# A change to a kernel

A Trainium2 kernel in Tile. Each change is traced through the code before it is run; then its result is given, and at the end why.

## The inputs

From the reference program:

~~~python
D_MODEL = 1024
BATCH = 1
SEQ = 256
DEPTH = 2
GRID_W = 64
CTX_LEN = 256
N_BRANCH = 4
BRANCH_W = 512
LRU_W = 512
LRU_BLOCKS = 8
LRU_BW = LRU_W // LRU_BLOCKS
LRU_CONV = 4
LRU_C = 8.0
GQA_HQ = 8
GQA_HKV = 2
GQA_DH = 64
WINDOW = 128
ATT_BLOCK = 128
MLA_H = 8
MLA_RQ = 384
MLA_RKV = 256
MLA_DN = 64
MLA_DR = 32
MLA_DV = 64
RET_H = 4
RET_DK = 128
RET_DV = 128
RET_CHUNK = 128
FF = 2816
ROPE_BASE = 10000.0
LN_EPS = 1e-5
MASK_VALUE = -1e30
DN_ALPHA = (2 * DEPTH) ** 0.25
DN_BETA = (8 * DEPTH) ** -0.25
IN_SIZES = (LRU_W, LRU_W, GQA_HQ * GQA_DH, GQA_HKV * GQA_DH, GQA_HKV * GQA_DH, MLA_RQ, MLA_RKV, MLA_DR, RET_H * RET_DK, RET_H * RET_DK, RET_H * RET_DV, RET_H * RET_DV, N_BRANCH * D_MODEL)
IN_COLS = sum(IN_SIZES)
kernel_name = 'hybrid_gated_parallel_diffusion_block'
~~~

The reference program's inputs, by name, type and shape:

~~~text
x: float32 [1, 256, 1024]
c: float32 [1, 1024]
ctx: float32 [1, 256, 1024]
c_ctx: float32 [1024]
w_mod: float32 [2, 1024, 9216]
b_mod: float32 [2, 9216]
ln_g: float32 [2, 3, 1024]
ln_b: float32 [2, 3, 1024]
ffn_w_in: float32 [2, 2, 1024, 5632]
ffn_w_out: float32 [2, 2, 2816, 1024]
w_in: float32 [2, 1024, 8608]
lru_conv_w: float32 [2, 4, 512]
lru_conv_b: float32 [2, 512]
lru_w_a: float32 [2, 2, 8, 64, 64]
lru_b_a: float32 [2, 2, 512]
lru_w_x: float32 [2, 2, 8, 64, 64]
lru_b_x: float32 [2, 2, 512]
lru_lambda: float32 [2, 2, 512]
gqa_sink: float32 [2, 8]
mla_q_norm: float32 [2, 384]
mla_kv_norm: float32 [2, 256]
mla_w_uq: float32 [2, 384, 768]
mla_w_ukv: float32 [2, 256, 1024]
ret_decay: float32 [2, 2, 4]
ret_gn_g: float32 [2, 512]
w_branch: float32 [2, 4, 512, 1024]
w_out: float32 [2, 1024, 1024]
~~~

## The kernel

This version passes the check below. Parts that the changes do not touch are left out, as marked.

~~~python
from contextlib import ExitStack
import numpy as np
import concourse.bass as bass
import concourse.tile as tile
from concourse import mybir
from concourse._compat import with_exitstack
F32 = mybir.dt.float32
F32R = mybir.dt.float32r
I32 = mybir.dt.int32
AF = mybir.ActivationFunctionType
ALU = mybir.AluOpType
AX = mybir.AxisListType
PSUM = bass.MemoryType.PSUM
D = 1024
KD = 8
L = 256
T = 512
DEPTH = 2
FF = 2816
KF = FF // 128
EPS = 1e-5
ALPHA = (2 * DEPTH) ** 0.25
LAT = slice(0, L)
CTX = slice(L, T)
OFF = {}
_o = 0
for _n, _s in (("ax", 512), ("ay", 512), ("bq", 512), ("bk", 128), ("bv", 128), ("cq", 384), ("ckv", 256),
               ("ckr", 32), ("dq", 512), ("dk", 512), ("dv", 512), ("dg", 512), ("gt", 4096)):
    OFF[_n] = _o
    _o += _s
PP = {}
_o = 0
for _n, _s in (("b_mod", 72), ("ln_g", 24), ("ln_b", 24), ("conv_w", 16), ("conv_b", 4), ("b_a", 8), ("b_x", 8),
               ("lam", 8), ("qn", 3), ("kvn", 2), ("gn", 4), ("sink", 8), ("dec", 8)):
    PP[_n] = (_o, _s)
    _o += _s
NPP = _o
CC = {}
# ... lines 39 to 43 left out
NCC = _o
# ... lines 45 to 62 left out
    def put(name, a):
        o, s = CC[name]
        c[:, o:o + s] = a
# ... lines 66 to 88 left out
class Kernel:
    def __init__(self, ctx, tc, ins, out, dbg=None):
        self.ctx, self.tc, self.nc, self.ins, self.out = ctx, tc, tc.nc, ins, out
        self.dbg = dbg or {}
        self.uid = 0
        self.lab = ""
        self.modq, self.every, self.tick = None, 1, 0
    def name(self, s):
        self.uid += 1
        return f"{self.lab}.{s}_{self.uid}"
    def dump(self, key, ap):
        if key in self.dbg:
            self.nc.gpsimd.dma_start(out=self.dbg[key], in_=ap)
    def pool(self, name, bufs, **kw):
        return self.ctx.enter_context(self.tc.tile_pool(name=name, bufs=bufs, **kw))
    def tmp(self, n=T):
        t = self.p_g.tile([128, T], F32, tag="tmp", bufs=5, name=self.name("tmp"))
        return t[:, :n] if n != T else t
    def sa(self, n):
        t = self.p_tmp.tile([128, T], F32, tag="sa", bufs=3, name=self.name("sa"))
        return t[:, :n] if n != T else t
    def ht(self, s=0):
        return self.p_tmp.tile([128, L], F32, tag=f"h{s}", bufs=5, name=self.name("ht"))
    def acc(self):
        return self.ps.tile([128, T], F32, tag="acc", bufs=4, name=self.name("acc"))
    def ps_s(self):
        return self.ps.tile([128, T], F32, tag="s", bufs=2, name=self.name("pss"))
    def ps_t(self):
        return self.ps.tile([128, T], F32, tag="t", bufs=2, name=self.name("pst"))
    def load_w(self, src, view, splits=None):
# ... lines 119 to 121 left out
        raw = self.p_w.tile([128, 1024], F32, tag="raw", bufs=self.raw_bufs, name=self.name("raw"))
        nc.sync.dma_start(out=raw[:, :n].rearrange("p (a b) -> p a b", b=b), in_=src)
        hi = self.p_w.tile([128, 1024], F32R, tag="hi", bufs=self.hi_bufs, name=self.name("hi"))
        lo = self.p_w.tile([128, 1024], F32R, tag="lo", bufs=self.hi_bufs, name=self.name("lo"))
# ... lines 126 to 133 left out
    def load_cols(self, w, k0, nk, c0, nc_):
        src = w[k0 * 128:(k0 + nk) * 128, c0:c0 + nc_].rearrange("(k p) c -> p k c", p=128)
        hi, lo = self.load_w(src, (nk, nc_))
        return (hi[:, :nk * nc_].rearrange("p (k c) -> p k c", c=nc_),
                lo[:, :nk * nc_].rearrange("p (k c) -> p k c", c=nc_))
    def mm3(self, out, wh, wl, xh, xl, start, stop):
        mm = self.nc.tensor.matmul
        mm(out, wh, xh, start=start, stop=False)
        mm(out, wh, xl, start=False, stop=False)
        mm(out, wl, xh, start=False, stop=stop)
    def gemm_cols(self, w, kt, c0, ncols, xh, xl, tok, evac, first=False, last=False):
        nb = (ncols + 127) // 128
        both = tok.stop == T
        halves = [(0, LAT), (1, CTX)]
        b0 = 0
        while b0 < nb:
            wide = 1 if last and both and kt > 8 and nb - b0 <= 2 else 2
            cw = min(128 * wide, ncols - b0 * 128)
            ku = 4 if wide == 2 else 8
            blocks = [(i, min(128, cw - i * 128)) for i in range((cw + 127) // 128)]
            staged = both and ((first and b0 == 0) or (last and b0 + wide >= nb))
            accs = [self.acc() for _ in blocks]
            accs2 = [self.acc() for _ in blocks] if staged and last else accs
# ... lines 157 to 180 left out
            else:
                for (i, m), a in zip(blocks, accs):
                    evac(b0 + i, a, (0, 1) if both else (0,))
            b0 += wide
    def split(self, src, hi, lo):
        self.nc.scalar.copy(out=hi, in_=src)
        self.nc.vector.tensor_tensor(out=lo, in0=src, in1=hi.bitcast(F32), op=ALU.subtract)
    def rsqrt(self, v, new):
        nc = self.nc
        y, t = new(), new()
        nc.vector.tensor_scalar(out=y.bitcast(I32), in0=v.bitcast(I32), scalar1=-0.5, scalar2=1597463007.0,
                                op0=ALU.mult, op1=ALU.add)
        nc.vector.tensor_scalar(out=v, in0=v, scalar1=-0.5, scalar2=None, op0=ALU.mult)
        for _ in range(3):
            nc.vector.tensor_tensor(out=t, in0=y, in1=y, op=ALU.mult)
            nc.vector.tensor_tensor(out=t, in0=t, in1=v, op=ALU.mult)
            nc.vector.scalar_tensor_tensor(out=y, in0=t, scalar=1.5, in1=y, op0=ALU.add, op1=ALU.mult)
        return y
    def setup(self):
        nc = self.nc
        self.raw_bufs, self.hi_bufs = 3, 4
        self.p_c = self.pool("consts", 1)
        self.p_x = self.pool("x", 1)
        self.p_w = self.pool("w", 3)
        self.p_tmp = self.pool("tmp", 5)
        self.ps = self.pool("ps", 2, space=PSUM)
        c = self.p_c.tile([128, 128], F32, name="ident")
        nc.gpsimd.dma_start(out=c, in_=self.ins["cc"][:, 0:128])
        self.ident = c
        self.pp = []
        for l in range(DEPTH):
            t = self.p_c.tile([128, NPP], F32, name=f"pp{l}")
            nc.gpsimd.dma_start(out=t, in_=self.ins["pp"][l])
            self.pp.append({k: t[:, o:o + s] for k, (o, s) in PP.items()})
        onesd = self.p_c.tile([128, 128], F32, name="onesd")
        nc.vector.memset(onesd, 1.0 / D)
        self.onesd = onesd
        self.R = [self.p_x.tile([128, T], F32, name=f"R{d}") for d in range(KD)]
        self.xh = [self.p_x.tile([128, T], F32R, name=f"xh{d}") for d in range(KD)]
        self.xl = [self.p_x.tile([128, T], F32R, name=f"xl{d}") for d in range(KD)]
        self.p_d = self.pool("spill", 1, space=bass.MemoryType.DRAM)
        self.mod = [self.p_c.tile([128, 9, KD, 2], F32, name=f"mod{l}") for l in range(DEPTH)]
        ct = self.p_c.tile([128, KD, 2], F32, name="ct")
        nc.gpsimd.dma_start(out=ct, in_=self.ins["cT"])
        self.s32 = self.p_c.tile([128, KD, 32], F32, name="s32")
        nc.vector.memset(self.s32, 0.0)
        nc.scalar.activation(out=self.s32[:, :, 0:2], in_=ct, func=AF.Silu)
    def softplus_neg(self, out, x, n):
        nc = self.nc
        sm = lambda nm: self.p_c.tile([128, n], F32, name=self.name(nm))
        ab, z, u, u2, p = sm("ab"), sm("z"), sm("u"), sm("u2"), sm("p")
        nc.vector.tensor_scalar(out=ab, in0=x, scalar1=-1.0, scalar2=None, op0=ALU.mult)
        nc.vector.tensor_tensor(out=ab, in0=ab, in1=x, op=ALU.min)
        nc.scalar.activation(out=z, in_=ab, func=AF.Exp)
        nc.vector.tensor_scalar(out=u, in0=z, scalar1=2.0, scalar2=None, op0=ALU.add)
        nc.vector.reciprocal(out=u, in_=u)
        nc.vector.tensor_tensor(out=u, in0=u, in1=z, op=ALU.mult)
        nc.vector.tensor_tensor(out=u2, in0=u, in1=u, op=ALU.mult)
        nc.vector.memset(p, 2.0 / 17)
        for k in (15, 13, 11, 9, 7, 5, 3, 1):
            nc.vector.tensor_tensor(out=p, in0=p, in1=u2, op=ALU.mult)
            nc.vector.tensor_scalar(out=p, in0=p, scalar1=2.0 / k, scalar2=None, op0=ALU.add)
        nc.vector.tensor_tensor(out=p, in0=p, in1=u, op=ALU.mult)
        nc.vector.tensor_scalar(out=out, in0=x, scalar1=-1.0, scalar2=0.0, op0=ALU.mult, op1=ALU.max)
        nc.vector.tensor_tensor(out=out, in0=out, in1=p, op=ALU.add)
    def small(self, n, nm):
        return self.p_c.tile([128, n], F32, name=self.name(nm))
    def derived(self):
        nc = self.nc
        self.dv = []
        for l in range(DEPTH):
            pp = self.pp[l]
            x = self.small(16, "spx")
            nc.vector.tensor_copy(out=x[:, 0:8], in_=pp["lam"])
            nc.vector.tensor_copy(out=x[:, 8:16], in_=pp["dec"])
            sp = self.small(16, "sp")
            self.softplus_neg(sp, x, 16)
            c2 = self.small(8, "c2")
            nc.vector.tensor_scalar(out=c2, in0=sp[:, 0:8], scalar1=-2.0, scalar2=None, op0=ALU.mult)
            lg = self.small(8, "lg")
            nc.vector.tensor_scalar(out=lg, in0=sp[:, 8:16], scalar1=-1.0, scalar2=None, op0=ALU.mult)
            hba = self.small(16, "hb")
            nc.vector.tensor_scalar(out=hba[:, 0:8], in0=pp["b_a"], scalar1=0.5, scalar2=None, op0=ALU.mult)
            nc.vector.tensor_scalar(out=hba[:, 8:16], in0=pp["b_x"], scalar1=0.5, scalar2=None, op0=ALU.mult)
            gn = self.small(4, "gnh")
            nc.vector.tensor_scalar(out=gn, in0=pp["gn"], scalar1=0.5, scalar2=None, op0=ALU.mult)
            ns = self.small(8, "nsink")
            nc.vector.tensor_scalar(out=ns, in0=pp["sink"], scalar1=-1.0, scalar2=None, op0=ALU.mult)
            self.dv.append({"c2": c2, "lg": lg, "hba": hba[:, 0:8], "hbx": hba[:, 8:16], "gn": gn, "nsink": ns})
    def mod_steps(self, l, k):
        nc = self.nc
        acc = self.ps_t()
        for kk in range(KD):
            raw = self.p_w.tile([128, 1024], F32, tag="raw", bufs=self.raw_bufs, name=self.name("mraw"))
            nc.sync.dma_start(out=raw, in_=self.ins["w_mod"][l, kk * 128:(kk + 1) * 128, k * D:(k + 1) * D])
            for c in range(4):
                nc.tensor.matmul(acc[32 * c:32 * c + 32, 0:256], self.s32[:, kk, :], raw[:, 256 * c:256 * c + 256],
                                 start=kk == 0, stop=kk == KD - 1, tile_position=(0, 32 * c))
            if kk < KD - 1:
                yield
        row = self.ht()
        nc.vector.tensor_copy(out=row, in_=acc[:, 0:256])
        pt = self.ps_t()
        for j in range(2):
            nc.tensor.transpose(pt[:, j * 128:(j + 1) * 128], row[:, j * 128:(j + 1) * 128], self.ident)
        for j in range(2):
            src = pt[:, j * 128:(j + 1) * 128].rearrange("p (c i) -> p c i", i=32)[:, :, 0:2]
            b = self.pp[l]["b_mod"][:, k * 8:(k + 1) * 8].rearrange("p (c j) -> p c j", j=2)[:, :, j:j + 1]
            dst = self.mod[l][:, k].rearrange("p (c j) i -> p c j i", j=2)[:, :, j, :]
            nc.vector.tensor_tensor(out=dst, in0=src, in1=b.to_broadcast([128, 4, 2]), op=ALU.add)
        yield
    def mod_queue(self, chunks, every):
        def steps():
            for c in chunks:
                yield from self.mod_steps(*c)
        self.modq, self.every, self.tick = steps(), every, 0
    def pump(self):
        self.tick += 1
        if self.modq is not None and self.tick % self.every == 0:
            if next(self.modq, 1) == 1:
                self.modq = None
    def mod_drain(self):
        if self.modq is not None:
            for _ in self.modq:
                pass
        self.modq = None
    def gate_scalar(self, l, k, f):
        g = self.p_c.tile([128, KD, 2], F32, name=self.name("g"))
        self.nc.vector.tensor_scalar(out=g, in0=self.mod[l][:, k], scalar1=f, scalar2=None, op0=ALU.mult)
        return g
    def affine(self, l, ks, kb, lnl=None, lni=None):
        nc = self.nc
        A = self.p_c.tile([128, KD, 2], F32, name=self.name("A"))
# ... lines 314 to 316 left out
        B = self.p_c.tile([128, KD, 2], F32, name=self.name("B"))
# ... lines 318 to 323 left out
    def modulate(self, d, n, AB, s):
        A, B = AB
        tok = slice(s * L, s * L + L)
        h = self.ht(s)
        self.nc.scalar.activation(out=h, in_=n[:, tok], func=AF.Identity, scale=A[:, d, s:s + 1], bias=B[:, d, s:s + 1])
        self.split(h, self.xh[d][:, tok], self.xl[d][:, tok])
    def residual(self, d, acc, G, streams):
        for s in streams:
            sl = slice(s * L, s * L + L)
            self.nc.vector.scalar_tensor_tensor(out=self.R[d][:, sl], in0=acc[:, sl], scalar=G[:, d, s:s + 1],
                                                in1=self.R[d][:, sl], op0=ALU.mult, op1=ALU.add)
    def ln_begin(self):
        self.ln = {}
    def ln_add(self, d, streams):
        nc, st = self.nc, self.ln
        if d == 0:
            st["sq"] = self.p_tmp.tile([128, T], F32, tag="ssq", bufs=1, name=self.name("ssq"))
            st["sr"] = self.p_tmp.tile([128, T], F32, tag="ssr", bufs=1, name=self.name("ssr"))
        for s in streams:
            tok = slice(s * L, s * L + L)
            r = self.R[d][:, tok]
            if d == 0:
                nc.scalar.activation(out=st["sq"][:, tok], in_=r, func=AF.Square)
                nc.gpsimd.tensor_copy(out=st["sr"][:, tok], in_=r)
                continue
            sq = self.ht(s)
            nc.scalar.activation(out=sq, in_=r, func=AF.Square)
            if d < KD - 1:
                nc.gpsimd.tensor_tensor(out=st["sq"][:, tok], in0=st["sq"][:, tok], in1=sq, op=ALU.add)
                nc.gpsimd.tensor_tensor(out=st["sr"][:, tok], in0=st["sr"][:, tok], in1=r, op=ALU.add)
            else:
                ps = self.ps_s()
                st[s] = pm, pq = ps[:, 0:L], ps[:, L:T]
                nc.tensor.matmul(pm, self.onesd, st["sr"][:, tok], start=True, stop=False)
                nc.tensor.matmul(pm, self.onesd, r, start=False, stop=True)
                nc.tensor.matmul(pq, self.onesd, st["sq"][:, tok], start=True, stop=False)
                nc.tensor.matmul(pq, self.onesd, sq, start=False, stop=True)
    def ln_end(self, s, AB, gb, out=None):
        nc, st = self.nc, self.ln
# ... lines 363 to 366 left out
        v = new()
        nc.scalar.activation(out=v, in_=pm, func=AF.Square)
        nc.vector.scalar_tensor_tensor(out=v, in0=pq, scalar=EPS, in1=v, op0=ALU.add, op1=ALU.subtract)
        rs = self.rsqrt(v, new)
        for d in range(KD):
# ... lines 372 to 375 left out
            if out is None:
                A, B = AB
                nc.gpsimd.tensor_scalar(out=r, in0=t, scalar1=g[:, d:d + 1], scalar2=b[:, d:d + 1],
                                        op0=ALU.mult, op1=ALU.add)
                h = new()
                nc.scalar.activation(out=h, in_=t, func=AF.Identity, scale=A[:, d, s:s + 1], bias=B[:, d, s:s + 1])
                self.split(h, self.xh[d][:, tok], self.xl[d][:, tok])
            else:
# ... lines 384 to 386 left out
    def ln_scalars(self, l, i, f):
        g = self.small(KD, "lng")
        b = self.small(KD, "lnb")
        self.nc.vector.tensor_scalar(out=g, in0=self.pp[l]["ln_g"][:, i * 8:(i + 1) * 8], scalar1=f, scalar2=None, op0=ALU.mult)
        self.nc.vector.tensor_scalar(out=b, in0=self.pp[l]["ln_b"][:, i * 8:(i + 1) * 8], scalar1=f, scalar2=None, op0=ALU.mult)
        return g, b
    def ffn(self, l, f, gate, streams, after):
        self.lab = f"ffn{l}{f}"
        nc = self.nc
        tok = slice(0, T if len(streams) == 2 else L)
        n = tok.stop
        w1, w2 = self.ins["ffn_w_in"][l, f], self.ins["ffn_w_out"][l, f]
        with self.tc.tile_pool(name=self.name("ffn"), bufs=1) as ph:
            hh = [ph.tile([128, T], F32R, name=self.name("hh")) for _ in range(KF)]
            hl = [ph.tile([128, T], F32R, name=self.name("hl")) for _ in range(KF)]
            for jp in range(KF // 2):
                sa = {}
                def ev_a(i, a, _s):
                    s = self.sa(n)
                    nc.scalar.activation(out=s, in_=a[:, tok], func=AF.Silu)
                    sa[i] = s
                def ev_b(i, a, _s):
                    j = jp * 2 + i
                    nc.vector.tensor_tensor(out=sa[i], in0=sa[i], in1=a[:, tok], op=ALU.mult)
                    self.split(sa[i], hh[j][:, tok], hl[j][:, tok])
                self.gemm_cols(w1, KD, jp * 256, 256, self.xh, self.xl, tok, ev_a, first=jp == 0)
                self.gemm_cols(w1, KD, FF + jp * 256, 256, self.xh, self.xl, tok, ev_b, first=jp == 0)
            G = gate()
            self.ln_begin()
            def ev_y(d, a, ss):
                self.residual(d, a, G, ss)
                self.ln_add(d, ss)
                if d == KD - 1:
                    after(ss[0])
            self.gemm_cols(w2, KF, 0, D, hh, hl, tok, ev_y, last=True)
    def g(self, dt=F32):
        return self.p_g.tile([128, T], dt, tag="g", bufs=self.g_bufs, name=self.name("g"))
    def mixer(self, l, after):
        nc = self.nc
        self.l = l
        self.both = l < DEPTH - 1
        self.streams = (0, 1) if self.both else (0,)
        self.tq = slice(0, T if self.both else L)
        self.g_bufs = 22
        with self.tc.tile_pool(name=self.name("mix"), bufs=1) as self.p_g:
            c = self.p_g.tile([128, NCC - 128], F32, name=self.name("cc"))
            nc.gpsimd.dma_start(out=c, in_=self.ins["cc"][:, 128:])
            self.cst = {k: c[:, o - 128:o - 128 + s] for k, (o, s) in CC.items() if k != "ident"}
            self.ones = self.p_g.tile([128, 128], F32, name=self.name("ones"))
            self.nc.vector.memset(self.ones, 1.0)
            self.onesh = self.p_g.tile([128, 128], F32, name=self.name("onesh"))
            self.nc.vector.memset(self.onesh, 1.0 / 128)
            self.win = self.ins["w_in"][l]
            n = self.tq.stop
            xd = [self.p_d.tile([128, n], F32, name=self.name("xd")) for _ in range(KD)]
            for d in range(KD):
                self.nc.gpsimd.dma_start(out=xd[d], in_=self.R[d][:, self.tq])
            self.M = self.R
            self.merged = False
            self.gqa_in()
            self.lru_in()
            out_b = self.gqa()
            self.mla_in()
            self.lru()
            self.lru_out()
            self.merge(1, out_b)
            out_c = self.mla()
            self.merge(0, self.xa)
            out_d = self.ret()
            self.merge(2, out_c)
            self.merge(3, out_d)
            self.finish(xd, after)
    def finish(self, xd, after):
        self.lab = "finish"
        l, tq = self.l, self.tq
# ... lines 462 to 466 left out
        G = self.gate_scalar(l, 5, 0.5)
        self.ln_begin()
        def ev(d, a, ss):
            self.residual(d, a, G, ss)
            self.ln_add(d, ss)
            if d == KD - 1:
                after(ss[0])
        self.gemm_cols(self.ins["w_out"][l], KD, 0, D, mh, ml, tq, ev, last=True)
    def proj(self, name, ncols, tok, evac, off=0, first=False):
        self.gemm_cols(self.win, KD, OFF[name] + off, ncols, self.xh, self.xl, tok, evac, first=first)
    def lru_in(self):
        self.lab = "lru_in"
        nc = self.nc
        pp = self.pp[self.l]
        self.xa = [None] * 4
        def ev(c, a, _s):
            x = self.g()
            self.xa[c] = x
            w = lambda j: pp["conv_w"][:, c * 4 + j:c * 4 + j + 1]
            nc.scalar.activation(out=x, in_=a, func=AF.Identity, scale=w(2), bias=pp["conv_b"][:, c:c + 1])
            a2 = a.rearrange("p (s t) -> p s t", s=2)
            x2 = x.rearrange("p (s t) -> p s t", s=2)
            for j, sh in ((0, -2), (1, -1), (3, 1)):
                o = slice(max(0, -sh), L - max(0, sh))
                i = slice(max(0, sh), L - max(0, -sh))
                nc.vector.scalar_tensor_tensor(out=x2[:, :, o], in0=a2[:, :, i], scalar=w(j), in1=x2[:, :, o],
                                               op0=ALU.mult, op1=ALU.add)
        self.proj("ax", 512, slice(0, T), ev)
    def lru(self):
        self.lab = "lru"
        nc = self.nc
        dv = self.dv[self.l]
        for c in range(4):
            gw = self.g().rearrange("p (d i c) -> p d i c", d=2, i=2)
            nc.gpsimd.dma_start(out=gw, in_=self.ins["lru_g"][self.l, :, c])
            x = self.xa[c]
            h = []
            for d in range(2):
                i = d * 4 + c
                sc = lambda k: dv[k][:, i:i + 1]
                t = self.g()
                ti = self.g()
                rc = self.g()
                pa = self.ps_t()
                nc.tensor.matmul(pa, gw[:, d, 0], x, start=True, stop=True)
                nc.scalar.activation(out=t, in_=pa, func=AF.Tanh, scale=0.5, bias=sc("hba"))
                px = self.ps_t()
                nc.tensor.matmul(px, gw[:, d, 1], x, start=True, stop=True)
                nc.scalar.activation(out=ti, in_=px, func=AF.Tanh, scale=0.5, bias=sc("hbx"))
                nc.scalar.activation(out=t, in_=t, func=AF.Tanh, scale=sc("c2"), bias=sc("c2"))
                nc.gpsimd.tensor_scalar(out=rc, in0=t, scalar1=-1.0, scalar2=1.0, op0=ALU.mult, op1=ALU.add)
                nc.vector.reciprocal(out=rc, in_=rc)
                nc.scalar.activation(out=t, in_=t, func=AF.Sqrt, scale=-1.0)
                nc.vector.scalar_tensor_tensor(out=ti, in0=ti, scalar=1.0, in1=x, op0=ALU.add, op1=ALU.mult)
                nc.gpsimd.tensor_tensor(out=t, in0=t, in1=rc, op=ALU.mult)
                nc.vector.tensor_tensor(out=ti, in0=ti, in1=t, op=ALU.mult)
                nc.gpsimd.tensor_scalar(out=rc, in0=rc, scalar1=2.0, scalar2=-1.0, op0=ALU.mult, op1=ALU.add)
                rv = slice(None) if d == 0 else slice(None, None, -1)
                cx, lt = (lambda z: z[:, CTX][:, rv]), (lambda z: z[:, LAT][:, rv])
                end = T - 1 if d == 0 else L
                nc.vector.tensor_tensor_scan(out=cx(t), data0=cx(rc), data1=cx(ti), initial=0.0,
                                             op0=ALU.mult, op1=ALU.add)
                nc.vector.tensor_tensor_scan(out=lt(t), data0=lt(rc), data1=lt(ti), initial=t[:, end:end + 1],
                                             op0=ALU.mult, op1=ALU.add)
                h.append(t)
            nc.gpsimd.tensor_tensor(out=x[:, self.tq], in0=h[0][:, self.tq], in1=h[1][:, self.tq], op=ALU.add)
    def lru_out(self):
        self.lab = "lru_out"
        nc = self.nc
        tq = self.tq
        def ev(c, a, _s):
            y = self.tmp(tq.stop)
            nc.scalar.activation(out=y, in_=a[:, tq], func=AF.Gelu_apprx_tanh)
            nc.gpsimd.tensor_tensor(out=self.xa[c][:, tq], in0=self.xa[c][:, tq], in1=y, op=ALU.mult)
        self.proj("ay", 512, tq, ev)
    def rope_shuffle(self, x, kind, nf, rows=slice(0, 128)):
        nc = self.nc
        t, u = self.ht(0), self.ht(1)
        xl = x[:, LAT]
        nc.vector.stream_shuffle(out=t, in_=xl, mask=[i ^ nf for i in range(32)])
        nc.gpsimd.tensor_tensor(out=u, in0=xl, in1=self.cst[kind + "cos"], op=ALU.mult)
        nc.vector.tensor_tensor(out=t, in0=t, in1=self.cst[kind + "sin"], op=ALU.mult)
        nc.vector.tensor_tensor(out=xl, in0=t, in1=u, op=ALU.add)
    def rope_perm(self, x):
        nc = self.nc
        p = self.ps_t()[:, LAT]
        u, t = self.ht(0), self.ht(1)
        xl = x[:, LAT]
        nc.tensor.matmul(p, self.cst["perm"], xl, start=True, stop=True)
        nc.gpsimd.tensor_tensor(out=u, in0=xl, in1=self.cst["rcos"], op=ALU.mult)
        nc.vector.tensor_tensor(out=t, in0=p, in1=self.cst["rsin"], op=ALU.mult)
        nc.vector.tensor_tensor(out=xl, in0=t, in1=u, op=ALU.add)
    def attend(self, scores, nk, scale, PT, j, nq, sink=None, mask=None):
# ... lines 560 to 565 left out
        st = self.p_tmp.tile([128, 8], F32, tag="st", bufs=8, name=self.name("st"))
        nc.vector.tensor_reduce(out=st[:, 0:1], in_=s, axis=AX.X, op=ALU.max)
        if sink is None:
            nc.vector.tensor_scalar(out=st[:, 1:2], in0=st[:, 0:1], scalar1=-scale, scalar2=None, op0=ALU.mult)
        else:
            nc.vector.tensor_scalar(out=st[:, 1:2], in0=st[:, 0:1], scalar1=-scale, scalar2=sink[1],
                                    op0=ALU.mult, op1=ALU.min)
        p = self.tmp(nk)
        nc.scalar.activation(out=p, in_=s, func=AF.Exp, scale=scale, bias=st[:, 1:2], accum_out=st[:, 2:3])
        den = st[:, 2:3]
        if sink is not None:
            nc.scalar.activation(out=st[:, 3:4], in_=st[:, 1:2], func=AF.Exp, bias=sink[0])
            nc.vector.tensor_tensor(out=st[:, 4:5], in0=st[:, 2:3], in1=st[:, 3:4], op=ALU.add)
            den = st[:, 4:5]
        nc.vector.reciprocal(out=st[:, 5:6], in_=den)
        nc.vector.tensor_scalar(out=p, in0=p, scalar1=st[:, 5:6], scalar2=None, op0=ALU.mult)
        nt = nk // 128
        pt = self.ps_t()
        for k in range(nt):
            nc.tensor.transpose(pt[:, k * 128:(k + 1) * 128], p[:, k * 128:(k + 1) * 128], self.ident)
        nc.scalar.copy(out=PT[:, :nt, j * 128:(j + 1) * 128], in_=pt[:, :nk].rearrange("p (k q) -> p k q", q=128))
    def pv_pair(self, PTs, V, kts, out, cols):
        nc = self.nc
        o = self.ps_t()[:, :256]
        for i, kt in enumerate(kts):
            for h in range(2):
                nc.tensor.matmul(o[64 * h:64 * h + 64, :], V(h, kt), PTs[h][:, i, :],
                                 start=i == 0, stop=i == len(kts) - 1, tile_position=(0, 64 * h))
        nc.vector.tensor_copy(out=out[:, cols], in_=o)
    def heads(self, qk, V, scale, out, sinks=None, window=False):
        nc = self.nc
        for s in self.streams:
            kts = [0, 1, 2, 3] if s == 0 else [2, 3]
            PTs = []
            for h in range(2):
                q, k = qk(h)
                PT = self.p_g.tile([128, 4, 256], F32, tag="PT", bufs=2, name=self.name("PT"))
                keys = slice(0, T) if s == 0 else CTX
                for j in range(2):
                    def sc(ps, q=q, k=k, j=j):
                        nc.tensor.matmul(ps, q[:, s * L + j * 128:s * L + (j + 1) * 128], k[:, keys],
                                         start=True, stop=True)
                    mask = None
                    if window and s == 0:
                        mb = self.cst["maskb"][:, j * 128:(j + 1) * 128]
                        mask = (slice(128, 256) if j == 0 else slice(0, 128), mb)
                    self.attend(sc, 512 if s == 0 else 256, scale, PT, j, 256, sinks(h) if sinks else None, mask)
                PTs.append(PT)
            self.pv_pair(PTs, V, kts, out, LAT if s == 0 else CTX)
    def gqa_in(self):
        self.lab = "gqa_in"
        nc = self.nc
        tq = self.tq
        self.gq = [None] * 4
        def ev_q(i, a, _s):
            t = self.g()
            nc.scalar.copy(out=t[:, tq], in_=a[:, tq])
            self.rope_shuffle(t, "g", 16)
            self.gq[i] = t
        self.proj("bq", 512, tq, ev_q, first=True)
        r = {}
        def ev_kv(i, a, _s):
            t = self.g()
            nc.scalar.copy(out=t, in_=a)
            if i == 0:
                self.rope_shuffle(t, "g", 16)
            r[i] = t
# ... lines 633 to 638 left out
        for k in range(4):
            nc.tensor.transpose(pt[:, k * 128:(k + 1) * 128], r[1][:, k * 128:(k + 1) * 128], self.ident)
        v = self.g()
        nc.scalar.copy(out=v, in_=pt)
        self.gv = v
    def gqa(self):
        self.lab = "gqa"
        outs = []
        pp, dv = self.pp[self.l], self.dv[self.l]
        for i in range(4):
            g = i // 2
            o = self.g()
            def qk(h):
                rows = slice(64 * h, 64 * h + 64)
                return self.gq[i][rows], self.gk[0 if g == h else 1][rows]
            self.heads(qk, lambda h, kt: self.gv[:, kt * 128 + g * 64:kt * 128 + g * 64 + 64], 64 ** -0.5, o,
                       sinks=lambda h: (pp["sink"][:, 2 * i + h:2 * i + h + 1], dv["nsink"][:, 2 * i + h:2 * i + h + 1]),
                       window=True)
            outs.append(o)
        return outs
    def rms(self, ps_sum, n, ncol):
        v = self.tmp(ncol)
        self.nc.vector.tensor_scalar(out=v, in0=ps_sum, scalar1=1.0 / n, scalar2=EPS, op0=ALU.mult, op1=ALU.add)
        return self.rsqrt(v, lambda: self.tmp(ncol))
    def rms_norm(self, raw, gam, tok):
        nc = self.nc
        n = tok.stop
        ps = self.ps_t()[:, :n]
        for i, x in enumerate(raw):
            sq = self.tmp(n)
            nc.scalar.activation(out=sq, in_=x[:, tok], func=AF.Square)
            nc.tensor.matmul(ps, self.ones, sq, start=i == 0, stop=i == len(raw) - 1)
        rs = self.rms(ps, 128 * len(raw), n)
        hi, lo = [], []
        for i, x in enumerate(raw):
# ... lines 674 to 676 left out
            self.split(x[:, tok], h[:, tok], lw[:, tok])
            hi.append(h)
            lo.append(lw)
        return hi, lo
    def mla_in(self):
        self.lab = "mla_in"
        nc = self.nc
        tq, full = self.tq, slice(0, T)
        ckv, cq = [], []
        def ev(lst, tok):
            def f(i, a, _s):
                t = self.g()
                nc.scalar.copy(out=t[:, tok], in_=a[:, tok])
                lst.append(t)
            return f
        self.proj("ckv", 256, full, ev(ckv, full))
        src = self.win[:, OFF["ckr"]:OFF["ckr"] + 32].rearrange("(k p) c -> p k c", p=128)
        rep = lambda t: t[:, 0:1024].rearrange("p (k r c) -> p k r c", k=8, r=4)
        sp = [((lambda t: t[:, 0:256].rearrange("p (k c) -> p k c", c=32)),
               (lambda t, r=r: rep(t)[:, :, r])) for r in range(4)]
        hi, lo = self.load_w(src, (8, 32), sp)
        a = self.acc()
        for k in range(KD):
# ... lines 700 to 708 left out
    def mla(self):
        self.lab = "mla"
        nc = self.nc
        tq, full = self.tq, slice(0, T)
        l = self.l
        outs = []
        for grp in range(2):
            wkv = self.ins["mla_w_ukv"][l][:, grp * 512:(grp + 1) * 512].rearrange("(k p) c -> p k c", p=128)
            src4 = lambda t: t.rearrange("p (k h c) -> p k h c", k=2, h=4)
            sp = []
            for k in range(2):
                sp.append(((lambda t, k=k: src4(t)[:, k, :, 0:64]),
                           (lambda t, k=k: t[:, k * 512:k * 512 + 256].rearrange("p (h c) -> p h c", c=64))))
                sp.append(((lambda t, k=k: src4(t)[:, k, :, 64:128]),
                           (lambda t, k=k: t[:, k * 512 + 256:k * 512 + 512].rearrange("p (h c) -> p h c", c=64))))
            hi, lo = self.load_w(wkv, (2, 512), sp)
            ch, cl = self.ckv
            kh = []
# ... lines 727 to 740 left out
            for t in range(4):
                a = self.acc()[:, 0:256]
                ts_ = slice(t * 128, t * 128 + 128)
                for k in range(2):
                    sl = slice(k * 512 + 256, k * 512 + 512)
                    nc.tensor.matmul(a, ch[k][:, ts_], hi[:, sl], start=k == 0, stop=False)
                    nc.tensor.matmul(a, ch[k][:, ts_], lo[:, sl], start=False, stop=False)
                    nc.tensor.matmul(a, cl[k][:, ts_], hi[:, sl], start=False, stop=k == 1)
                nc.vector.tensor_copy(out=vt[t // 2][:, (t % 2) * 256:(t % 2) * 256 + 256], in_=a)
            ch, cl = self.cq
            qa = [self.acc() for _ in range(3)]
            for k0, nk in ((0, 2), (2, 1)):
                wq = self.ins["mla_w_uq"][l][k0 * 128:(k0 + nk) * 128, grp * 384:(grp + 1) * 384].rearrange(
                    "(k p) c -> p k c", p=128)
                srcq = lambda t, nk=nk: t[:, :nk * 384].rearrange("p (k h c) -> p k h c", k=nk, h=4)
                sp = []
                for k in range(nk):
                    sp.append(((lambda t, k=k: srcq(t)[:, k, :, 0:64]),
                               (lambda t, k=k: t[:, k * 384:k * 384 + 256].rearrange("p (h c) -> p h c", c=64))))
                    sp.append(((lambda t, k=k: srcq(t)[:, k, :, 64:96]),
                               (lambda t, k=k: t[:, k * 384 + 256:k * 384 + 384].rearrange("p (h c) -> p h c", c=32))))
                hi, lo = self.load_w(wq, (nk, 384), sp)
                for b in range(3):
                    for k in range(nk):
# ... lines 765 to 782 left out
            for pr in range(2):
                o = self.g()
                self.heads(lambda h: (qh[2 * pr + h], kh[2 * pr + h]),
                           lambda h, kt: vt[kt // 2][:, (kt % 2) * 256 + (2 * pr + h) * 64:(kt % 2) * 256 + (2 * pr + h) * 64 + 64],
                           96 ** -0.5, o)
                outs.append(o)
        return outs
    def ret(self):
        outs = []
        dd = [self.g() for _ in range(4)]
        for i in range(4):
            self.nc.gpsimd.dma_start(out=dd[i], in_=self.ins["dd"][:, i])
        for hp in range(2):
            outs += self.ret_heads(hp, dd)
        return outs
    def ret_heads(self, hp, dd):
        nc = self.nc
        self.lab = "ret"
        tq, full = self.tq, slice(0, T)
        dv = self.dv[self.l]
        rq, rk, rg = [None] * 2, [None] * 2, [None] * 2
        def ev(lst, tok):
            def f(i, a, _s):
                t = self.g()
                nc.scalar.copy(out=t[:, tok], in_=a[:, tok])
                self.rope_perm(t)
                lst[i] = t
            return f
        self.proj("dk", 256, full, ev(rk, full), off=hp * 256)
        self.proj("dq", 256, tq, ev(rq, tq), off=hp * 256)
        rv = [self.g() for _ in range(2)]
        accs = [self.acc()[:, 0:256] for _ in range(4)]
        for k0 in (0, 4):
            hi, lo = self.load_cols(self.win, k0, 4, OFF["dv"] + hp * 256, 256)
            for t in range(4):
                ts_ = slice(t * 128, t * 128 + 128)
                for k in range(4):
                    kk = k0 + k
                    nc.tensor.matmul(accs[t], self.xh[kk][:, ts_], hi[:, k], start=kk == 0, stop=False)
                    nc.tensor.matmul(accs[t], self.xh[kk][:, ts_], lo[:, k], start=False, stop=False)
                    nc.tensor.matmul(accs[t], self.xl[kk][:, ts_], hi[:, k], start=False, stop=kk == KD - 1)
        for t in range(4):
            nc.vector.tensor_copy(out=rv[t // 2][:, (t % 2) * 256:(t % 2) * 256 + 256], in_=accs[t])
        def ev_g(i, a, _s):
            t = self.tmp(tq.stop)
            nc.scalar.activation(out=t, in_=a[:, tq], func=AF.Tanh, scale=0.5)
            w = self.g()
            nc.vector.scalar_tensor_tensor(out=w[:, tq], in0=t, scalar=1.0, in1=a[:, tq], op0=ALU.add, op1=ALU.mult)
            rg[i] = w
        self.proj("dg", 256, tq, ev_g, off=hp * 256)
        outs = []
        for i in range(2):
            h = 2 * hp + i
            lf, lb = dv["lg"][:, h:h + 1], dv["lg"][:, 4 + h:5 + h]
            wl, wc = self.g(), self.g()
            t = self.tmp()
            nc.gpsimd.tensor_scalar(out=t, in0=dd[1], scalar1=lb, scalar2=None, op0=ALU.mult)
            nc.vector.scalar_tensor_tensor(out=wl, in0=dd[0], scalar=lf, in1=t, op0=ALU.mult, op1=ALU.add)
            nc.scalar.activation(out=wl, in_=wl, func=AF.Exp)
            nc.scalar.activation(out=wc, in_=dd[2], func=AF.Exp, scale=lf)
            t2 = self.tmp()
            nc.scalar.activation(out=t2, in_=dd[3], func=AF.Exp, scale=lb)
            nc.gpsimd.tensor_tensor(out=wc, in0=wc, in1=t2, op=ALU.add)
            o = self.g()
            for s in self.streams:
                kts = [0, 1, 2, 3] if s == 0 else [2, 3]
                S = self.p_g.tile([128, 4, 256], F32, tag="PT", bufs=2, name=self.name("SW"))
                q = rq[i][:, s * L:s * L + L]
                for ik, kt in enumerate(kts):
                    ps = self.ps_s()[:, 0:256]
                    nc.tensor.matmul(ps, rk[i][:, kt * 128:(kt + 1) * 128], q, start=True, stop=True)
                    w = wl if (s == 1 or kt < 2) else wc
                    nc.vector.scalar_tensor_tensor(out=S[:, ik], in0=ps, scalar=128 ** -0.5,
# ... lines 856 to 858 left out
                for ik, kt in enumerate(kts):
                    v = rv[kt // 2][:, (kt % 2) * 256 + i * 128:(kt % 2) * 256 + i * 128 + 128]
                    nc.tensor.matmul(po, v, S[:, ik], start=ik == 0, stop=ik == len(kts) - 1)
                nc.scalar.copy(out=o[:, s * L:s * L + L], in_=po)
            n = tq.stop
            sq = self.tmp(n)
            nc.scalar.activation(out=sq, in_=o[:, tq], func=AF.Square)
            pm, pq = self.ps_s()[:, :n], self.ps_s()[:, :n]
            nc.tensor.matmul(pm, self.onesh, o[:, tq], start=True, stop=True)
            nc.tensor.matmul(pq, self.onesh, sq, start=True, stop=True)
            m2 = self.tmp(n)
# ... lines 870 to 874 left out
            nc.vector.scalar_tensor_tensor(out=o[:, tq], in0=o[:, tq], scalar=dv["gn"][:, h:h + 1], in1=rs,
                                           op0=ALU.mult, op1=ALU.mult)
# ... lines 877 to 879 left out
    def merge(self, k, br):
        self.lab = f"merge{k}"
        nc = self.nc
        tq = self.tq
        n = tq.stop
        bh = [self.p_g.tile([128, T], F32R, tag="br", bufs=8, name=self.name("bh")) for _ in range(4)]
        bl = [self.p_g.tile([128, T], F32R, tag="br", bufs=8, name=self.name("bl")) for _ in range(4)]
# ... lines 887 to 892 left out
            def ev_g(i, a, _s):
                t = self.sa(n)
                nc.scalar.activation(out=t, in_=a[:, tq], func=AF.Tanh, scale=0.5)
                tg[i] = t
            def ev_p(i, a, _s):
                d = 2 * dp + i
                if first:
                    nc.vector.scalar_tensor_tensor(out=self.M[d][:, tq], in0=tg[i], scalar=1.0, in1=a[:, tq],
                                                   op0=ALU.add, op1=ALU.mult)
                else:
                    nc.vector.scalar_tensor_tensor(out=tg[i], in0=tg[i], scalar=1.0, in1=a[:, tq],
                                                   op0=ALU.add, op1=ALU.mult)
                    nc.gpsimd.tensor_tensor(out=self.M[d][:, tq], in0=self.M[d][:, tq], in1=tg[i], op=ALU.add)
            self.proj("gt", 256, tq, ev_g, off=k * D + dp * 256)
            self.gemm_cols(self.ins["w_branch"][self.l, k], 4, dp * 256, 256, bh, bl, tq, ev_p)
    def run(self):
# ... lines 909 to 915 left out
        AB = self.affine(0, 1, 0)
# ... lines 917 to 933 left out
    def ln_step(self, affine, scalars, out=None):
        made = []
        def after(s):
            if not made:
                self.mod_drain()
                made.extend([affine() if affine else None, scalars()])
            self.ln_end(s, *made, out=out)
        return after
@with_exitstack
def block(ctx: ExitStack, tc: tile.TileContext, ins, out, dbg=None):
    Kernel(ctx, tc, ins, out, dbg).run()
def layout(inputs):
# ... lines 946 to 957 left out
        pp.append(np.concatenate(parts, axis=1))
# ... lines 959 to 969 left out
def kernel(**inputs):
# ... lines 971 to 974 left out
    for name, arr in layout(inputs).items():
        arrays[f"in_{name}"] = arr
        aps[name] = nc.dram_tensor(f"in_{name}", arr.shape, mybir.dt.from_np(arr.dtype), kind="ExternalInput").ap()
    out = nc.dram_tensor("out_0", (D, L), F32, kind="ExternalOutput").ap()
# ... lines 979 to 983 left out
~~~

## The check

Each version is built for the chip and then run in the instruction-level simulator with its race detector on. The run must end, and the outputs must be finite and agree with the reference within bounds. A version can fail by a data race, a semaphore race, a deadlock, NaN or inf, wrong values, a read of memory that it has not written, or a refusal by the build. The simulator fills memory that was never written with NaN and refuses most reads of bytes that still belong to an earlier tile. Tile gives a tile its slot at its first write; tiles of one tag take their slots in the order in which the code first writes them, while other ready work may be reordered; a deadlock over slots is found when the kernel is built.

## Change 1, to the kernel above

~~~diff
--- before.py
+++ after.py
@@ -257,6 +257,8 @@
             self.softplus_neg(sp, x, 16)
             c2 = self.small(8, "c2")
             nc.vector.tensor_scalar(out=c2, in0=sp[:, 0:8], scalar1=-2.0, scalar2=None, op0=ALU.mult)
+            c4 = self.small(8, "c4")
+            nc.vector.tensor_scalar(out=c4, in0=sp[:, 0:8], scalar1=-4.0, scalar2=None, op0=ALU.mult)
             lg = self.small(8, "lg")
             nc.vector.tensor_scalar(out=lg, in0=sp[:, 8:16], scalar1=-1.0, scalar2=None, op0=ALU.mult)
             hba = self.small(16, "hb")
@@ -266,7 +268,7 @@
             nc.vector.tensor_scalar(out=gn, in0=pp["gn"], scalar1=0.5, scalar2=None, op0=ALU.mult)
             ns = self.small(8, "nsink")
             nc.vector.tensor_scalar(out=ns, in0=pp["sink"], scalar1=-1.0, scalar2=None, op0=ALU.mult)
-            self.dv.append({"c2": c2, "lg": lg, "hba": hba[:, 0:8], "hbx": hba[:, 8:16], "gn": gn, "nsink": ns})
+            self.dv.append({"c2": c2, "c4": c4, "lg": lg, "hba": hba[:, 0:8], "hbx": hba[:, 8:16], "gn": gn, "nsink": ns})
     def mod_steps(self, l, k):
         nc = self.nc
         acc = self.ps_t()
@@ -427,7 +429,7 @@
         self.both = l < DEPTH - 1
         self.streams = (0, 1) if self.both else (0,)
         self.tq = slice(0, T if self.both else L)
-        self.g_bufs = 22
+        self.g_bufs = 18
         with self.tc.tile_pool(name=self.name("mix"), bufs=1) as self.p_g:
             c = self.p_g.tile([128, NCC - 128], F32, name=self.name("cc"))
             nc.gpsimd.dma_start(out=c, in_=self.ins["cc"][:, 128:])
@@ -496,40 +498,51 @@
         self.lab = "lru"
         nc = self.nc
         dv = self.dv[self.l]
-        for c in range(4):
-            gw = self.g().rearrange("p (d i c) -> p d i c", d=2, i=2)
-            nc.gpsimd.dma_start(out=gw, in_=self.ins["lru_g"][self.l, :, c])
-            x = self.xa[c]
-            h = []
-            for d in range(2):
-                i = d * 4 + c
-                sc = lambda k: dv[k][:, i:i + 1]
-                t = self.g()
-                ti = self.g()
-                rc = self.g()
+        for cp in range(2):
+            t4 = self.p_g.tile([128, 4, T], F32, tag="t4", bufs=1, name=self.name("t4"))
+            rcs = []
+            gws = []
+            for i in range(4):
+                c, d = 2 * cp + i // 2, i % 2
+                if d == 0:
+                    gw = self.g()
+                    nc.gpsimd.dma_start(out=gw, in_=self.ins["lru_g"][self.l, :, c].rearrange("p d i c -> p (d i c)"))
+                    gws.append(gw.rearrange("p (d i c) -> p d i c", d=2, i=2))
+                ix = d * 4 + c
+                sc = lambda k: dv[k][:, ix:ix + 1]
+                t, rc = t4[:, i], self.g()
+                e = self.tmp()
                 pa = self.ps_t()
-                nc.tensor.matmul(pa, gw[:, d, 0], x, start=True, stop=True)
+                nc.tensor.matmul(pa, gws[-1][:, d, 0], self.xa[c], start=True, stop=True)
                 nc.scalar.activation(out=t, in_=pa, func=AF.Tanh, scale=0.5, bias=sc("hba"))
+                nc.scalar.activation(out=e, in_=t, func=AF.Exp, scale=sc("c4"), bias=sc("c4"))
+                nc.scalar.activation(out=t, in_=t, func=AF.Tanh, scale=sc("c2"), bias=sc("c2"))
+                nc.vector.tensor_scalar(out=rc, in0=e, scalar1=0.5, scalar2=0.5, op0=ALU.mult, op1=ALU.add)
+                nc.vector.scalar_tensor_tensor(out=e, in0=t, scalar=-1.0, in1=rc, op0=ALU.add, op1=ALU.mult)
+                nc.vector.scalar_tensor_tensor(out=rc, in0=e, scalar=2.0, in1=rc, op0=ALU.add, op1=ALU.mult)
+                rcs.append(rc)
+            nc.scalar.activation(out=t4, in_=t4, func=AF.Sqrt, scale=-1.0)
+            for i in range(4):
+                c, d = 2 * cp + i // 2, i % 2
+                ix = d * 4 + c
+                x, s, rc = self.xa[c], t4[:, i], rcs[i]
+                u = self.g()
                 px = self.ps_t()
-                nc.tensor.matmul(px, gw[:, d, 1], x, start=True, stop=True)
-                nc.scalar.activation(out=ti, in_=px, func=AF.Tanh, scale=0.5, bias=sc("hbx"))
-                nc.scalar.activation(out=t, in_=t, func=AF.Tanh, scale=sc("c2"), bias=sc("c2"))
-                nc.gpsimd.tensor_scalar(out=rc, in0=t, scalar1=-1.0, scalar2=1.0, op0=ALU.mult, op1=ALU.add)
-                nc.vector.reciprocal(out=rc, in_=rc)
-                nc.scalar.activation(out=t, in_=t, func=AF.Sqrt, scale=-1.0)
-                nc.vector.scalar_tensor_tensor(out=ti, in0=ti, scalar=1.0, in1=x, op0=ALU.add, op1=ALU.mult)
-                nc.gpsimd.tensor_tensor(out=t, in0=t, in1=rc, op=ALU.mult)
-                nc.vector.tensor_tensor(out=ti, in0=ti, in1=t, op=ALU.mult)
-                nc.gpsimd.tensor_scalar(out=rc, in0=rc, scalar1=2.0, scalar2=-1.0, op0=ALU.mult, op1=ALU.add)
+                nc.tensor.matmul(px, gws[i // 2][:, d, 1], x, start=True, stop=True)
+                nc.scalar.activation(out=u, in_=px, func=AF.Tanh, scale=0.5, bias=dv["hbx"][:, ix:ix + 1])
+                nc.vector.scalar_tensor_tensor(out=u, in0=u, scalar=1.0, in1=x, op0=ALU.add, op1=ALU.mult)
+                nc.vector.tensor_tensor(out=s, in0=s, in1=rc, op=ALU.mult)
+                nc.vector.tensor_tensor(out=u, in0=u, in1=s, op=ALU.mult)
+                nc.vector.tensor_scalar(out=rc, in0=rc, scalar1=2.0, scalar2=-1.0, op0=ALU.mult, op1=ALU.add)
                 rv = slice(None) if d == 0 else slice(None, None, -1)
                 cx, lt = (lambda z: z[:, CTX][:, rv]), (lambda z: z[:, LAT][:, rv])
                 end = T - 1 if d == 0 else L
-                nc.vector.tensor_tensor_scan(out=cx(t), data0=cx(rc), data1=cx(ti), initial=0.0,
+                nc.vector.tensor_tensor_scan(out=cx(s), data0=cx(rc), data1=cx(u), initial=0.0,
                                              op0=ALU.mult, op1=ALU.add)
-                nc.vector.tensor_tensor_scan(out=lt(t), data0=lt(rc), data1=lt(ti), initial=t[:, end:end + 1],
+                nc.vector.tensor_tensor_scan(out=lt(s), data0=lt(rc), data1=lt(u), initial=s[:, end:end + 1],
                                              op0=ALU.mult, op1=ALU.add)
-                h.append(t)
-            nc.gpsimd.tensor_tensor(out=x[:, self.tq], in0=h[0][:, self.tq], in1=h[1][:, self.tq], op=ALU.add)
+                if d == 1:
+                    nc.gpsimd.tensor_tensor(out=x[:, self.tq], in0=t4[:, i - 1, self.tq], in1=s[:, self.tq], op=ALU.add)
     def lru_out(self):
         self.lab = "lru_out"
         nc = self.nc
~~~

### Trace

1. The hunks in order:
   - `derived`: adds `c4` [128,8] and `-4.0 * sp` on VectorE.
   - `dv` dictionary: key `"c4"` added.
   - `mixer`: `g_bufs` goes from 22 to 18. The tag "g" of `p_g` has slots of 128 x 512 F32, 2048 bytes per partition.
   - `lru`: loops over pairs `cp`. A tile `t4` [128,4,512], tag "t4", bufs 1, takes 8192 bytes per partition. `rcs` holds four "g" tiles, `gws` holds two, `u` is a "g" tile per trip, and `e` is a "tmp" tile. PSUM use stays with `ps_t`, tag "t". Reciprocal is replaced by Exp plus a Newton step, and the Sqrts by one over `t4`.

2. `c4`: `sp[:, 0:8]` is written by `self.softplus_neg(sp, x, 16)` before the read. `dv[k][:, ix:ix + 1]` with ix = 0..7 stays within 8 columns. The cost is 32 data bytes per layer before padding. The name is defined before use, so this closes.

3. Space: four fewer "g" slots free 4 x 2048 = 8192 bytes. `t4` adds 4 x 512 x 4 = 8192 bytes. The mix pool is balanced to the byte. The constants grow slightly; NCC and other left-out tiles prevent a full total.

4. Arithmetic: let y = c2(1 + t'). The second Tanh gives t = tanh(y). The Exp gives e = exp(2y), since c4 = 2 c2. Is 1/(1 - tanh y) equal to (1 + exp(2y))/2? It is: 1 - tanh y = 2/(1 + exp(2y)). Then `e = (t - 1) * rc` and `rc = (e + 2) * rc` make one Newton step, rc(2 - (1 - t)rc). y is at most 0, so Exp stays in (0, 1] and there is no overflow. The Sqrt takes -t >= 0. The values agree with the removed reciprocal.

5. Order inside a trip: `e` must read t' before the Tanh overwrites `t`. Both are on ScalarE in program order, and Tile tracks the write-after-read on `t4`. Sqrt reads all four rows after their writers and after the VectorE read `in0=t`, both as tracked dependences on one tile. Closed by the tile access history.

6. Second loop: for i = 0, c = 2cp and d = 0; u reads `gws[0][:, 0, 1]`. For i = 1, c is unchanged, d = 1, and the sum `t4[:, 0] + t4[:, 1]` lands in `x`. For i = 3, c = 2cp + 1 and the sum is of rows 2 and 3. Is `x` overwritten before a matmul needs it? Both `pa` and `px` for that c are issued earlier in code, so no. The lambdas `cx`, `lt` and `sc` are called within their trip. `initial=s[:, end:end + 1]` reads column 511 for d = 0 and 256 for d = 1, the last context column each scan wrote. This closes.

7. Operand legality: GpSimd touches only `t4` and `x`, both SBUF. `px` and `pa` are PSUM, read by ScalarE. `gw` gets a DMA of 512 columns through `"p d i c -> p (d i c)"`, and the view splits the same 512 into d, i, c. Closes.

8. "tmp" and "t" tags: `e` has its last reader in its own trip, so five slots rotate. Each `ps_t` tile is read by one activation before its slot is wanted two tiles later. No cycle there.

9. Tag "g" now has 18 slots. Who holds them when `lru` starts? `self.xa` holds 4, from `x = self.g()` in `lru_in`, each read until `merge(0, self.xa)`. `out_b` holds 4, from `o = self.g()`, until `merge(1, out_b)`. The tiles of `gq`, `gk` and `gv` end with `gqa`.

10. `mla_in` comes before `lru`. `self.ckv` and `self.cq` are read in `mla`, after `lru`, for both groups: `ch, cl = self.ckv` with k in 0..1, and `ch, cl = self.cq` with 384 rows, so 3. `rms_norm` returns `hi` and `lo`, hence 2 x 2 + 2 x 3 = 10 resident tiles. Their allocation lines (674 to 676) are left out. Which printed tag can hold ten? "br" has 8 and is needed whole by `merge(1)` before `mla`. "tmp" has 5 and is cycled by `lru` and `lru_out`. `g(self, dt=F32)` with its dtype argument is the printed one that fits. A separate unseen tag would cost 20 KiB more; it cannot be excluded by a printed line, but nothing printed shows one.

11. With ten in "g", the count at `lru` is 4 + 4 + 10 = 18 before its first `gw`. Can the scheduler free some early? The splits of `out_b` in `merge(1)` need only "br" slots and are ready work, so the four `out_b` tiles may be released ahead. That leaves at least 14. The ten cannot go early: their readers in `mla` feed later "g" tiles (`kh` and `qh` by the pattern, though those lines are left out), which may not be first written before `lru`'s. `xa` is `lru`'s own operand.

12. Does the old body fit 22 on this count? It needs at most gw + h[0] + t + ti + rc = 5, so 14 + 5 = 19, with room for one more tile from `mla_in`. It fits, consistent with the passing kernel. Without the early release, 18 + 5 = 23 would not, so that release is likely on this reading.

13. New body, cp = 0, first loop, order of first writes: gw0 (15), rc0 (16), rc1 (17), gw1 (18), rc2 wants a 19th slot. What could release? gw0 is read again by the `px` matmuls of the second loop; rc0 and rc1 are read in `in1=rc` there. Those lines follow `nc.scalar.activation(out=t4, in_=t4, func=AF.Sqrt, scale=-1.0)` for the `s * rc` product, which needs all four rows. Could the `px` matmuls run early to release gw0? Their `u` tile is also "g" and is first written after rc3. So rc2 waits on tiles that wait on rc2: a cycle.

14. The later phases, checked independently of lines 674 to 676. In `ret`, layer 0, hp = 0: out_c 4, dd 4, rk 2, rq 2, rv 2, rg 2 make 16; wl and wc make 18; rk, rq and wl are still needed for s = 1, but wc is not, so `o` can take its slot. Here an early split of `out_c` into "br" for `merge(2)` could free four more. With hp = 1 the plain count is 20, which fits 22 and not 18.

15. Weighing: arithmetic, operands and the byte balance close. The cut of "g" by four slots meets a body that now holds six tiles across the Sqrt instead of five at most in rotation. The `lru` cycle follows if the ten MLA operand tiles are in "g", which the printed tags favour; `ret` adds a second overflow unless reordering saves it. The forecast is a slot deadlock found at build time, met at rc2 of the first `cp`.

Verdict before the run: it deadlocks (chance of passing: 17 in 100).

### Result

The version deadlocked.

~~~text
DeadlockException: Deadlock detected!
Tile merge1.acc_880_5043 (needed by I-5051, InstMatmult from kernel.py::141) is waiting for a slot of tag 'acc' of pool 'ps' (bufs=4); all of that tag's slots are held by lru_out.acc_852_4891, lru_out.acc_853_4892, lru_out.acc_862_4959, lru_out.acc_863_4960.
Tile merge1.hi_901_5177 (needed by I-5179, InstTensorCopy from kernel.py::127) is waiting for a slot of tag 'hi' of pool 'w' (bufs=4); all of that tag's slots are held by merge1.hi_883_5047, merge1.hi_886_5077, merge1.hi_893_5113, merge1.hi_898_5147.
Tile merge1.raw_915_5275 (needed by I-5276, InstDMACopy from kernel.py::123) is waiting for a slot of tag 'raw' of pool 'w' (bufs=3); all of that tag's slots are held by merge1.raw_900_5175, merge1.raw_907_5211, merge1.raw_912_5245.
Tile lru.g_814_4738 (needed by I-4739, InstDMACopy from kernel.py::509) is waiting for a slot of tag 'g' of pool 'ffn00.mix_517' (bufs=18); all of that tag's slots are held by lru.g_807_4716, lru.g_808_4718, lru.g_811_4728, lru_in.g_580_3733, lru_in.g_581_3738, lru_in.g_590_3805, lru_in.g_591_3810, mla_in.g_762_4530, mla_in.g_789_4666, mla_in.g_790_4667, mla_in.g_791_4671, mla_in.g_792_4672, mla_in.g_800_4701, mla_in.g_801_4702, mla_in.g_802_4706, mla_in.g_803_4707, mla_in.g_804_4711, mla_in.g_805_4712.
If the tiles on a line above must be live at the same time, raise bufs= for their tag or give some of them another tag.
  line 992, in kernel: with tile.TileContext(nc) as tc:
~~~

## Trying a fix

Step 13's cycle, met one tile earlier: g_814 is the second `gw`. The 18 holders are `gw`, two `rc`, four `lru_in` and eleven `mla_in` tiles, one above step 10's ten. Fifteen plus seven (`gws` 2, `rcs` 4, `u`) needs 22; `t4` can borrow idle "PT".

~~~diff
--- before.py
+++ after.py
@@ -430,5 +430,5 @@
         self.streams = (0, 1) if self.both else (0,)
         self.tq = slice(0, T if self.both else L)
-        self.g_bufs = 18
+        self.g_bufs = 22
         with self.tc.tile_pool(name=self.name("mix"), bufs=1) as self.p_g:
             c = self.p_g.tile([128, NCC - 128], F32, name=self.name("cc"))
@@ -500,5 +500,5 @@
         dv = self.dv[self.l]
         for cp in range(2):
-            t4 = self.p_g.tile([128, 4, T], F32, tag="t4", bufs=1, name=self.name("t4"))
+            t4 = [self.p_g.tile([128, 2, T], F32, tag="PT", bufs=2, name=self.name("t4")) for _ in range(2)]
             rcs = []
             gws = []
@@ -511,5 +511,5 @@
                 ix = d * 4 + c
                 sc = lambda k: dv[k][:, ix:ix + 1]
-                t, rc = t4[:, i], self.g()
+                t, rc = t4[i // 2][:, i % 2], self.g()
                 e = self.tmp()
                 pa = self.ps_t()
@@ -522,9 +522,10 @@
                 nc.vector.scalar_tensor_tensor(out=rc, in0=e, scalar=2.0, in1=rc, op0=ALU.add, op1=ALU.mult)
                 rcs.append(rc)
-            nc.scalar.activation(out=t4, in_=t4, func=AF.Sqrt, scale=-1.0)
+            for th in t4:
+                nc.scalar.activation(out=th, in_=th, func=AF.Sqrt, scale=-1.0)
             for i in range(4):
                 c, d = 2 * cp + i // 2, i % 2
                 ix = d * 4 + c
-                x, s, rc = self.xa[c], t4[:, i], rcs[i]
+                x, s, rc = self.xa[c], t4[i // 2][:, i % 2], rcs[i]
                 u = self.g()
                 px = self.ps_t()
@@ -543,5 +544,5 @@
                                              op0=ALU.mult, op1=ALU.add)
                 if d == 1:
-                    nc.gpsimd.tensor_tensor(out=x[:, self.tq], in0=t4[:, i - 1, self.tq], in1=s[:, self.tq], op=ALU.add)
+                    nc.gpsimd.tensor_tensor(out=x[:, self.tq], in0=t4[i // 2][:, 0, self.tq], in1=s[:, self.tq], op=ALU.add)
     def lru_out(self):
         self.lab = "lru_out"
~~~

The peak in `lru` is 15 + 7 = 22, which just fits; `mla` and `ret` get back the 22 slots they passed with. Each half of `t4` has the 4096 bytes of a "PT" slot, idle between `gqa` and `mla`, so the mix pool keeps its passing size less nothing; only `c4` adds constants. The risks are the zero margin in "g" and the untested Newton values. Chance of passing: 85 in 100.

The patched version passed the check.

The run confirms the cure: 22 slots admit the `lru` body. It was not run on a chip. "needs 22" is too high: two tag "t" slots let both `px` matmuls of the first `gw` finish before `u`, so 21 could do, and the margin in "g" is then one, not zero. Given up are the joint Sqrt, now two, the cut of "g", and overlap: `mla`'s "PT" tiles wait for `lru`. The `t4` move was not tested alone. That "PT" is idle between `gqa` and `mla`, and that all eleven `mla_in` tiles stay live through `lru`, rests in part on left-out lines.

## Why change 1 failed

The rule is in the message: a tile waits while live tiles hold every slot of its tag, and the build refuses when none of them can leave first. Before the change 22 slots stood against a count of 19, and in code order each trip of `lru` finished its reads of `rc` before the next trip took its own.

On a chip. The build stops while the instructions are being ordered, so no program exists and nothing reaches a chip.

The trace in hindsight. Step 13 decided it: tiles held across the Sqrt leave "g" without a slot.

Step 10's "10 resident tiles" counts only `self.ckv` and `self.cq`; the message lists 11 from `mla_in`, so step 11's "4 + 4 + 10 = 18" should be 19, which leaves 15 once `out_b` is released. Step 12, "14 + 5 = 19", should be 15 + 4 = 19, and its "18 + 5 = 23" should be 19 + 4 = 23: the `px` matmul of d = 1, the last reader of `gw`, ends before that trip's `ti` is first written. Step 13, "gw1 (18), rc2 wants a 19th slot", is false: `gw1` itself is the 19th, as the blocked `InstDMACopy` shows; step 15's "met at rc2" falls with it. Step 13's "Their `u` tile is also "g"" names the wrong bar to freeing `gw0`: the `px` matmul writes a tag "t" tile and needs no `u`; what holds it back is the order of tag "t" behind the `pa` tile of trip 2.

Steps 10 and 11 guessed at left-out lines. The holder list settles that the MLA tiles sit in "g" and that `out_b` had been released. The `ret` overflow at 18 slots was never reached; the patched version has 22, against step 14's plain count of 20.

To carry over. When a change cuts a tag's `bufs` or keeps its tiles live for longer, as a loop split around one joint instruction does, add the tiles that earlier phases still hold to those that cannot leave before the next first write, and compare the sum with the slots. A count in code order can be too high, since other ready work may release a tile early. Balanced bytes do not show that the slots suffice.
